# A change to a kernel

A Trainium2 kernel in raw Bass. Each change is traced through the code before it is run; then its result is given, and at the end why.

## The inputs

From the reference program:

~~~python
D_MODEL = 1024
BATCH = 1
SEQ = 1024
DEPTH = 1
N_META = 16
EPS = 1e-6
N_BRANCH = 4
POOL_WINDOWS = (2, 4, 8, 16)
POOL_GROUP = 64
POOL_W = POOL_GROUP * 4
MLA_HEADS = 8
QK_NOPE = 64
QK_ROPE = 32
V_DIM = 64
Q_RANK = 256
KV_RANK = 128
ROPE_THETA = 10000.0
MLA_W = MLA_HEADS * V_DIM
Q_BLOCK = 128
CONF_W = 256
CONF_K = 31
SC_W = 256
SC_K = 3
IN_SPLITS = (POOL_W, POOL_W,
             Q_RANK, KV_RANK, QK_ROPE, MLA_W,
             2 * CONF_W, CONF_W,
             3 * SC_W, SC_W,
             N_BRANCH * D_MODEL)
IN_W = sum(IN_SPLITS)
N_MEM = 256
D_MIX = D_MODEL
ML_HEADS = 4
ML_DH = D_MIX // 2 // ML_HEADS
ML_W = ML_HEADS * ML_DH
ML_CHUNK = 64
CONV_W = 4
FX_HEADS = 8
FX_DH = (D_MIX - ML_W) // FX_HEADS
FX_W = FX_HEADS * FX_DH
X_HEADS = 4
X_DH = D_MODEL // X_HEADS
D_FF = 4 * D_MODEL
IN_SIZES = (2 * ML_W, ML_W, ML_W, ML_HEADS, ML_HEADS, FX_W, FX_W, FX_W, FX_HEADS)
IN_COLS = 4 * ML_W + 2 * ML_HEADS + 3 * FX_W + FX_HEADS
def setup_inputs(seed=0):
    out = dict(first_inputs(seed))
    for name, value in second_inputs(seed + 1).items():
        if name != "x":
            out[name + "_2"] = value
    return out
def setup_inputs(seed=0):
    import zlib
    import numpy as np
    out = dict(_drawn_inputs(seed))
    spreads = {}
    factors = {'gate_bias': 8.0,
     'q_norm_g': 8.0,
     'kv_norm_g': 8.0,
     'conf_dw_b': 4.3,
     'conf_ln_g': 2.965,
     'conf_ln_b': 7.571,
     'ml_conv_b_2': 8.0,
     'ml_b_i_2': 64.0,
     'ml_b_f_2': 42.072,
     'fx_b_f_2': 34.928,
     'ln_x_2': 6.886,
     'ln_mem_2': 4.911}
    for name, (base, spread) in spreads.items():
        noise = np.random.default_rng([zlib.crc32(name.encode()), seed]).standard_normal(out[name].shape)
        drawn = base * np.exp(spread * noise) if base else spread * noise
        out[name] = __import__('jax').numpy.asarray(drawn.astype(out[name].dtype))
    for name, factor in factors.items():
        out[name] = (out[name] * factor).astype(out[name].dtype)
    return out
~~~

## The kernel

This version passes the check below. Parts that the changes do not touch are left out, as marked.

~~~python
from contextlib import ExitStack, contextmanager
import numpy as np
import concourse.bass as bass
from concourse import mybir
F32 = mybir.dt.float32
F32R = mybir.dt.float32r
ALU = mybir.AluOpType
ACT = mybir.ActivationFunctionType
AX = mybir.AxisListType
ds = bass.ds
P = 128
D = 1024
KT = D // P
S = 1024
ST = S // P
# ... lines 16 to 60 left out
GROWS = ("pre", "post", "ln1", "lnx", "lnmem", "ln2", "lnf")
# ... lines 62 to 86 left out
ML_HALVES = [(kind, h, hb) for group in ((("q", 1), ("k", 1), ("o", 0)), (("q", 2), ("k", 2), ("o", 1)), (("q", 3), ("k", 3), ("o", 2)),
                                         (("o", 3),)) for kind, h in group for hb in range(2)]
# ... lines 89 to 138 left out
TILES = (4, 5, 6, 7, 0, 1, 2, 3)
# ... lines 140 to 155 left out
def block_kernel(nc, x_d, meta_d, units_d, blocks_d, vecs_d, grows_d, consts_d, rope_d, poolw_d, mem_d, out_d):
    negm_d = nc.dram_tensor("negm_rows", [4, S], F32, kind="Internal").ap()
    c_d = nc.dram_tensor("c_rows", [8, 2, S], F32, kind="Internal").ap()
    nc_d = nc.dram_tensor("minus_c_rows", [8, 2, S], F32, kind="Internal").ap()
    inv_d = nc.dram_tensor("inverse_rows", [2, ST, P], F32, kind="Internal").ap()
    memh_d = nc.dram_tensor("mem_hi_rows", [P, KT, 256], F32, kind="Internal").ap()
    meml_d = nc.dram_tensor("mem_lo_rows", [P, KT, 256], F32, kind="Internal").ap()
    vops_d = nc.dram_tensor("token_operands", [7, 2, P, 4 * HB], F32, kind="Internal").ap()
    spill_d = nc.dram_tensor("x_spill", [P, ST, D], F32, kind="Internal").ap()
# ... lines 165 to 168 left out
    with ctx:
# ... lines 170 to 198 left out
        def ar(name, offset, shape, dt=F32):
            return at(name, arena_base, offset, shape, dt)
# ... lines 201 to 205 left out
        X = xr("X", 0, [P, ST, D])
        M = xr("M", 0, [P, KT, S])
        mix = xr("mix", 0, [P, KT, S])
        def norm_temps(tag, o):
            return (ar(f"{tag}_g", o, [P, D]), ar(f"{tag}_xn", o + 4096, [P, 2, D]), ar(f"{tag}_sq", o + 12288, [P, D]))
        pre_t = norm_temps("pre", 0)
        meta_x = ar("meta_x", 16384, [P, D])
# ... lines 213 to 247 left out
        c_diag = ar("c_diag", 78592, [P, ST, P])
        sc_c = ar("sc_c", 0, [P, 2, L])
        sc_u = ar("sc_u", 8320, [P, 2, L])
        sc_y = ar("sc_y", 16640, [P, 2, S])
        sc_sil = ar("sc_sil", 24832, [P, 2, S])
        sc_hi = ar("sc_hi", 33024, [P, 2, S], F32R)
        sc_lo = ar("sc_lo", 41216, [P, 2, S], F32R)
        pv = ar("pv", 0, [P, 2, L])
        win_a = ar("win_a", 8320, [P, L])
        win_b = ar("win_b", 12480, [P, L])
        pool_p = ar("pool_p", 16640, [P, 2, S])
        pool_sil = ar("pool_sil", 24832, [P, 2, S])
        pool_hi = ar("pool_hi", 0, [P, 2, S], F32R)
        pool_lo = ar("pool_lo", 8192, [P, 2, S], F32R)
        Y = ar("Y", 0, [P, ST, D])
        post_g = ar("post_g", 33024, [P, D])
        post_sq = ar("post_sq", 37120, [P, HB])
        ln1_t = norm_temps("ln1", 41216)
        ml_v = ar("ml_v", 0, [P, ST, 4, P + 1])
        rows = {nm: ar(f"row_{nm}", 16512 + 4096 * j, [P, S]) for j, nm in
                enumerate(("f", "e", "lf", "b", "u", "m", "one", "t"))}
        qz = ar("qz", 83136, [P, 2, 3 + S])
        ml_hi = (xr("ml_hi0", 16384, [P, 2, S], F32R), ar("ml_hi1", 16512, [P, 2, S], F32R))
        ml_lo = (xr("ml_lo0", 24576, [P, 2, S], F32R), ar("ml_lo1", 24704, [P, 2, S], F32R))
        negm_bc = ar("negm_bc", 32960, [P, S])
        decay = ar("decay", 37056, [P, 2, HB])
        ml_pT = ar("ml_pT", 41152, [P, ST, HB])
        ml_h = ar("ml_h", 57536, [P, ST, P])
        ml_sq = ar("ml_sq", 61632, [P, ST, P])
        decays = (decay, ar("decay2", 91392, [P, 2, HB]))
        dmasks = (ar("dmask", 65728, [P, 2, P]), ar("dmask2", 95488, [P, 2, P]))
        conv = ar("conv", 66752, [P, 2, S])
        fx_vraw = xr("fx_vraw", 16384, [P, 4, ST, P])
        fx_qa, fx_ka = ar("fx_qa", 0, [P, 2, S], F32R), ar("fx_ka", 8192, [P, 2, S], F32R)
        fx_qb, fx_kb = ar("fx_qb", 16384, [P, 2, S], F32R), ar("fx_kb", 24576, [P, 2, S], F32R)
        fx_th, fx_tl = ar("fx_th", 32768, [P, 5, HB], F32R), ar("fx_tl", 43008, [P, 5, HB], F32R)
        fx_p = ar("fx_p", 53248, [P, 2816])
        fx_vs = ar("fx_vs", 64512, [P, 2, ST, P], F32R)
        fx_o = ar("fx_o", 72704, [P, S])
        fx_low = ar("fx_low", 76800, [P, 2, 256])
        fx_ident, fx_future = ar("fx_ident", 78848, [P, P], F32R), ar("fx_future", 79360, [P, P], F32R)
        fx_inv = ar("fx_inv", 79872, [P, S])
        fx_row = ar("fx_row", 83968, [P, 2, P])
        x_kT = ar("x_kT", 88064, [P, KT, 256])
        x_kh, x_kl = ar("x_kh", 0, [P, KT, 256], F32R), ar("x_kl", 88064, [P, KT, 256], F32R)
        x_vh, x_vl = ar("x_vh", 8192, [P, 3, 2, 256], F32R), ar("x_vl", 81920, [P, 3, 2, 256], F32R)
        x_qh, x_ql = ar("x_qh", 32768, [P, 2, S], F32R), ar("x_ql", 40960, [P, 2, S], F32R)
        x_p = ar("x_p", 28672, [P, 4, 256])
        x_th, x_tl = ar("x_th", 49152, [P, 2, S], F32R), ar("x_tl", 57344, [P, 2, S], F32R)
        x_oa, x_ob = ar("x_oa", 16384, [P, 6, HB]), (ar("x_ob0", 0, [P, 3, HB]), ar("x_ob1", 88064, [P, 3, HB]))
        mem_x = ar("mem_x", 74944, [P, 2, D])
        mem_hi = ar("mem_hi", 79872, [P, KT, 256], F32R)
        mem_lo = ar("mem_lo", 88064, [P, KT, 256], F32R)
        mem_hi_x = ar("mem_hi_x", 65536, [P, KT, 256], F32R)
# ... lines 302 to 308 stand in the diff
            return nc.alloc_sbuf_tensor_at(name, list(shape), dt, offset=base + offset)
        a_lo_base = a_base + KT * A_PITCH * 4
        A_raw = nc.alloc_sbuf_tensor_at("A_lo_raw", [P, KT, A_PITCH], F32, offset=a_lo_base)[:, :, A_PITCH - L:A_PITCH]
        def quadrant(a, q):
            k, c = 4 * (q % 2), META + HB * (1 - q // 2)
            return a[:, k:k + 4, c:c + HB]
        ff_raw = [chunk("ff_raw0", w_base, 0), ar("ff_raw1", 81920, [P, 4, HB]), ar("ff_raw2", 32768, [P, 4, HB]),
                  ar("ff_raw3", 40960, [P, 4, HB]), ar("ff_raw4", 49152, [P, 4, HB])]
        ff_wh = [chunk("ff_wh0", w_base, 8192, dt=F32R), ar("ff_wh1", 65536, [P, 4, HB], F32R)]
        ff_wl = [chunk("ff_wl0", w_base, 16384, dt=F32R), ar("ff_wl1", 73728, [P, 4, HB], F32R)]
        Q11, Q12, Q21, Q22 = (ar(f"ff_q{q}", 8192 * j, [P, 4, HB]) for j, q in enumerate((11, 12, 21, 22)))
        Y2 = ar("ff_y2", 57344, [P, 4, HB])
        tok_t2, tok_t3, tok_t1 = ar("tok_t2", 0, [P, 4, HB]), ar("tok_t3", 16384, [P, 4, HB]), ar("tok_t1", 24576, [P, 4, HB])
        tok_t4 = ar("tok_t4", 57344, [P, 4, HB])
        lnf_t = (ar("lnf_g", 90112, [P, D]), ar("lnf_xn", 16384, [P, 2, D]), ar("lnf_sq", 0, [P, D]))
        wo_hi, wo_lo = ar("wo_hi", 57856, [P, 4, 1024], F32R), ar("wo_lo", 74240, [P, 4, 1024], F32R)
        wxo_hi, wxo_lo = ar("wxo_hi", 65536, [P, 4, 1024], F32R), ar("wxo_lo", 32768, [P, 4, 1024], F32R)
        wout_hi, wout_lo = ar("wout_hi", 32768, [P, 4, 1024], F32R), ar("wout_lo", 49152, [P, 4, 1024], F32R)
        mem_hi_a, mem_lo_a = A_hi[:, 4:8, META:META + HB], A_lo[:, 4:8, META:META + HB]
        ps = ctx.enter_context(nc.psum_tensor("ps", [P, 8, HB], F32))
        def pair(k):
            return ps[:, 2 * k:2 * k + 2, :]
        def quad(k):
            return ps[:, 4 * k:4 * k + 4, 0:L // 4]
        def quarters(a):
            return a.rearrange("p (a b) -> p a b", a=4)
        w_landed = [sem("w_landed0"), sem("w_landed1")]
        w_hi_ready, w_lo_ready, unit_done = sem("w_hi_ready"), sem("w_lo_ready"), sem("unit_done")
        settled = sem("settled")
        act_chain, dve_chain = sem("act_chain"), sem("dve_chain")
        consts_in, meta_in, late_in, x_in = sem("consts_in"), sem("meta_in"), sem("late_in"), [sem(f"x_in{c}") for c in range(4)]
        in_evac = sem("in_evac")
        in_evac_v = sem("in_evac_v")
        s_norm = {k: sem(f"norm_{k}") for k in ("g", "std", "xn", "tr", "hi", "lo")}
        NORM = {"pre": (0, 0), "ln1": (9, 16), "lnmem": (17, 32), "lnx": (19, 48), "ln2": (27, 64)}
        STD = {"pre": 0, "ln1": 9, "lnmem": 17, "lnx": 19, "ln2": 27}
        NORM_END = {"pre": 9, "ln1": 17, "lnmem": 19, "lnx": 27, "ln2": 35}
        st_sq, st_col, st_std, st_diag, st_bc, cq_f, cq_h, cq_l = (sem(f"cq_{k}") for k in
            ("sq", "col", "std", "diag", "bc", "f", "h", "l"))
        kr_ready = sem("kr_ready")
        mx = {k: sem(f"mx_{k}") for k in ("fd", "zeros", "q", "k", "meta", "v", "sc", "nm", "p", "t", "ph", "pl", "vh", "vl", "ml", "pv", "o",
                                          "inv", "row", "inv_out", "inv_in", "sil", "si", "g", "hi", "out")}
        fx = {k: sem(f"fx_{k}") for k in ("half", "q_hi", "q_lo", "dup0", "dup1", "sc", "nm", "p", "t", "ph", "pl", "vh", "vl", "pv",
                                          "o", "inv", "row", "inv_out", "inv_in", "out", "ones")}
        mem_moved = sem("mem_moved")
        cz, cln_f, cln_pe, cln_sq, cln_std, cln_diag, cln_n, cln_s, cln_f2, cln_hi, cln_lo = (
            sem(f"conf_{k}") for k in ("z", "conv", "pe", "sq", "std", "diag", "norm", "silu", "prod", "hi", "lo"))
        g_sig, g_mul = sem("gate_sig"), sem("gate_mul")
        GATED = {"mla": 0, "conf": KT, "sc": 2 * KT, "pool": 3 * KT}
        sc_f, sc_h, sc_l = sem("sc_f"), sem("sc_h"), sem("sc_l")
        pl_p, pl_mm, pl_f, pl_h, pl_l = (sem(f"pool_{k}") for k in ("p", "mm", "f", "h", "l"))
        sp_hi, sp_lo = sem("split_hi"), sem("split_lo")
        SPLIT = {"m": 0, "mix": KT, "xo": 2 * KT}
        x_moved = sem("x_moved")
# ... lines 363 to 370 left out
        ff_old = {"bank": ("sc", 64), "sum": ("nm", 64), "act": ("p", 72), "dve": ("pl", 88), "uh": ("ph", 80), "ul": ("o", 32),
                  "us": ("inv", 8), "q11": ("k", 26), "q21": ("v", 8), "q12": ("vh", 24), "q22": ("sil", 8), "add": ("ml", 16),
                  "copy": ("row", 8), "t2": ("q", 16), "t4": ("g", 4), "th": ("hi", 4), "tl": ("out", 4), "wh": ("meta", 2), "wl": ("si", 4)}
        ff = {"g": consts_in} | {k: mx[of] for k, (of, _) in ff_old.items()}
        fb = {"g": 32} | {k: value for k, (_, value) in ff_old.items()}
# ... lines 376 to 381 left out
        def _(sp):
# ... lines 383 to 508 left out
            sp.dma_start(lnf_t[0][:, :], grows_d[6:7, :].to_broadcast([P, D])).then_inc(ff["g"], 16)
# ... lines 510 to 512 left out
            sp.wait_ge(s_norm["lo"], NORM["ln2"][0] + 4)
            token_store(0, 0)
            token_store(1, 1)
            sp.wait_ge(s_norm["lo"], NORM_END["ln2"])
# ... lines 517 to 550 left out
            for o, t in enumerate(TILES):
                sp.wait_ge(s_norm["xn"], NORM_END["ln2"] + o + 1)
# ... lines 553 to 687 left out
        def _(pe):
# ... lines 689 to 1498 left out
            def ln2_tile(o):
                banks_read = {0: ST + 2, 1: ST + 4, 4: ST + 6, 5: ST + 8}.get(o)
                norm_tile("ln2", ln2_t[1], o, LN2_PAIRS[o], (lambda o: pe.wait_ge(sw["w_xo"], banks_read)) if banks_read else None)
            sweep_tiles(n0 + 4, wxo_hi, wxo_lo, A_hi, A_lo, META, lambda o: pe.wait_ge(sw["w_xo"], o + 1),
                        lambda o: ln2_tile(o - 3) if o >= 3 else None)
            def ff_product(n, between=None):
# ... lines 1505 to 1510 left out
                if n == 0:
                    pe.wait_ge(s_norm["lo"], NORM["ln2"][0] + 4)
                elif n == 6:
                    pe.wait_ge(s_norm["lo"], NORM_END["ln2"])
# ... lines 1515 to 1538 left out
        def _(act):
# ... lines 1540 to 1579 left out
            class Norm:
                def __init__(self, name, src, xn_t, dst_hi, order, col, off, pairs=(0, 1), ready=None):
# ... lines 1582 to 1584 left out
                    act.dma_start(xn_t[0][:, :], grows_d[j:j + 1, :].to_broadcast([P, D])).then_inc(s_norm["g"], 16)
                def stats(self):
# ... lines 1587 to 1591 left out
                    fn(stat[:, c + 8:c + 9], stat[:, c:c + 1], ACT.Sqrt, scale=1.0 / D, bias=vec("eps")).then_inc(s_norm["std"], 1)
# ... lines 1593 to 1607 left out
            act.dma_start(pre_t[0][:, :], grows_d[0:1, :].to_broadcast([P, D])).then_inc(s_norm["g"], 16)
# ... lines 1609 to 1618 left out
            fn(stat[0:META, 17:18], stat[0:META, 16:17], ACT.Sqrt, scale=1.0 / D, bias=vec("eps", rows=slice(0, META)))\
                .then_inc(s_norm["std"], 1)
            for t in range(ST + 1):
                if t < ST:
                    act.wait_ge(x_in[t // 2], 16)
                    chain(fn(pre_t[2][:, :], X[:, t, :], ACT.Square, accum_out=stat[:, t:t + 1]))
                    fn(stat[:, 8 + t:9 + t], stat[:, t:t + 1], ACT.Sqrt, scale=1.0 / D, bias=vec("eps")).then_inc(s_norm["std"], 1)
# ... lines 1626 to 1871 left out
            act.dma_start(post_g[:, :], grows_d[1:2, :].to_broadcast([P, D])).then_inc(late_in, 16)
            n0 = FIRST["w_o"]
            def take_y(hb, o, t):
# ... lines 1875 to 1878 left out
                if hb:
                    fn(stat[:, 24 + t:25 + t], stat[:, c:c + 1], ACT.Sqrt, scale=1.0 / D, bias=stat[:, 16 + t:17 + t])\
# ... lines 1881 to 1953 left out
            def ml_take(m):
                kind, h, hb = ML_HALVES[m]
# ... lines 1956 to 1960 left out
                if kind == "o":
                    fn(mix[:, h, cols], ps[:, 4 + m % 2, :], ACT.Sigmoid).then_inc(ml["z"], 1)
                else:
                    u = "qk".index(kind)
# ... lines 1965 to 2226 left out
            ln2 = Norm("ln2", lambda t: X[:, t, :], ln2_t, A_hi, TILES, 0, META, LN2_PAIRS,
                       ready=lambda o: act.wait_ge(sw["w_xo"], ST + o + 1))
            def ln2_high(o):
                t, pr = TILES[o], LN2_PAIRS[o]
                act.wait_ge(s_norm["tr"], NORM["ln2"][0] + o + 1)
# ... lines 2232 to 2238 left out
            for o in range(ST):
                if o >= 4:
                    ln2_high(o - 4)
                ln2.stats()
            def token_high(i):
                slot, src = ((2, tok_t2), (0, tok_t1), (1, tok_t3), (2, tok_t4))[i]
                if i == 0:
                    act.wait_ge(ff["t2"], fb["t2"] + 4)
                else:
                    act.wait_ge(ff_out[slot], OUT_BASE + 32)
                    act.wait_ge(ff["bank"], fb["bank"] + 4 * i)
                if i >= 2:
                    act.wait_ge(ff["t4"], fb["t4"] + 2)
                fn(quadrant(A_hi, slot), src[:, :, :], ACT.Copy).then_inc(ff["th"], 1)
# ... lines 2253 to 2265 left out
                    act.wait_ge(ff["bank"], fb["bank"] + 4 * n + b + 1)
                    if n == 1 and b == 0:
                        act.wait_ge(ff["t4"], fb["t4"] + 1)
                        act.wait_ge(ff["tl"], fb["tl"] + 1)
                    fn(Q11[:, b, :], ps[:, bank, :], ACT.Relu).then_inc(ff["act"], 1)
                    act.wait_ge(ff["act"], fb["act"] + ff_act_evac(n, b))
                    square(Q11, b, "q11")
                elif j == 3:
                    act.wait_ge(ff["bank"], fb["bank"] + 4 * n + b + 1)
                    if b == 0:
                        act.wait_ge(*((ff["ul"], fb["ul"] + 14 * g) if g else (ff["tl"], fb["tl"] + 2)))
                    fn(Q22[:, b, :], ps[:, bank, :], ACT.Identity).then_inc(ff["act"], 1)
                else:
                    q, count = ((Q21, "q21"), (Q12, "q12"))[j - 5]
                    act.wait_ge(ff["dve"], fb["dve"] + ff_dve_evac(n, b))
                    chain(fn(q[:, b, :], q[:, b, :], ACT.Relu))
                    square(q, b, count)
            def square_22(g):
                for e in range(2):
                    part = slice(2 * e, 2 * e + 2)
                    act.wait_ge(ff["add"], fb["add"] + 2 * g + e + 1)
                    chain(fn(Q22[:, part, :], Q22[:, part, :], ACT.Relu))
                    square(Q22, part, "q22")
            def square_high(g, j):
                n = 14 * g + 7 + j
                slot = ff_slot(n)
                act.wait_ge(ff["bank"], fb["bank"] + 4 * (n - 4) + 4)
                if n < 11:
                    act.wait_ge(ff_out[slot], OUT_BASE + (32 if slot == 3 else 64))
                src = (Q11, Q21, quadrant(A_raw, slot), Q12, Q11, Q21, Q22)[j]
                for e in range(2):
                    part = slice(2 * e, 2 * e + 2)
                    if j == 0:
                        act.wait_ge(ff["q11"], fb["q11"] + 4 * g + 4)
                    elif j == 1:
                        act.wait_ge(ff["q21"], fb["q21"] + 4 * g + 2 * e + 2)
                    elif j == 6:
                        act.wait_ge(ff["q22"], fb["q22"] + 2 * g + 2)
                    else:
                        act.wait_ge(ff["us"], fb["us"] + 8 * g + {2: (2, 5), 3: (7, 8), 4: (1, 4), 5: (3, 6)}[j][e])
                    fn(quadrant(A_hi, slot)[:, part, :], src[:, part, :], ACT.Copy).then_inc(ff["uh"], 1)
            ff_high(1)
            for o in range(4, ST):
                ln2_high(o)
            for n in range(FF_N):
                m, j, g = n // 7, n % 7, n // 14
                if n and n + 1 < FF_N:
                    ff_high(n + 1)
                if n:
                    ff_take(n - 1, 3)
                if m % 2 == 0 and j == 4:
                    square_high(g, 0)
                if m % 2 == 0 and j == 5:
                    square_22(g)
                if m % 2 == 0 and j == 6:
# ... lines 2321 to 2329 stand in the diff
                if o == 4:
                    act.wait_ge(ff["sum"], fb["sum"] + 8 * FF_GROUPS + 3)
                act.wait_ge(ff["dve"], fb["dve"] + ff_dve_evac(FF_N - 2 + o // 4, o % 4))
                chain(fn(lnf_t[2][:, :], X[:, t, :], ACT.Square, accum_out=stat[:, t:t + 1]))
                fn(stat[:, 8 + t:9 + t], stat[:, t:t + 1], ACT.Sqrt, scale=1.0 / D, bias=vec("eps")).then_inc(s_norm["std"], 1)
        @block.vector
        def _(dve):
            chain = Chain(dve, dve_chain)
            v = nc.vector
            class Norm:
                def __init__(self, name, src, xn_t, dst_hi, dst_lo, order, col, off, pairs=(0, 1)):
                    self.name, self.src, self.t, self.hi, self.lo = name, src, xn_t, dst_hi, dst_lo
                    self.order, self.col, self.off, self.pairs = order, col, off, pairs
                    self.c0, self.g0 = NORM[name]
                    self.next = 0
                def xn(self):
                    o, c = self.next, self.col + 8 + self.next
                    self.next += 1
                    if o == 0:
                        dve.wait_ge(s_norm["g"], self.g0 + 16)
                    dve.wait_ge(s_norm["std"], STD[self.name] + o + 1)
                    chain(v.reciprocal(stat[:, c:c + 1], stat[:, c:c + 1]))
                    if o >= 2:
                        dve.wait_ge(s_norm["tr"], self.c0 + o - 1)
                    v.scalar_tensor_tensor(self.t[1][:, o % 2, :], self.src(self.order[o]), stat[:, c:c + 1], self.t[0][:, :],
                                           ALU.mult, ALU.mult).then_inc(s_norm["xn"], 1)
                def low(self, o):
                    dve.wait_ge(s_norm["hi"], self.c0 + o + 1)
                    cols = slice(self.off + self.order[o] * P, self.off + (self.order[o] + 1) * P)
                    v.tensor_tensor(self.lo[:, :, cols], pair(self.pairs[o % len(self.pairs)]).rearrange("p a (b c) -> p (a b) c", c=P),
                                    self.hi[:, :, cols].bitcast(F32), ALU.subtract).then_inc(s_norm["lo"], 1)
                def run(self):
                    if self.next == 0:
                        self.xn()
                    for o in range(len(self.order)):
                        if self.next < len(self.order) and self.next <= o + 1:
                            self.xn()
                        self.low(o)
            dve.wait_ge(s_norm["g"], 16)
            g, xn, _ = pre_t
            for t in range(-1, ST):
                if t < 0:
                    dve.wait_ge(s_norm["std"], 1)
                    chain(v.reciprocal(stat[0:META, 17:18], stat[0:META, 17:18]))
                    v.scalar_tensor_tensor(xn[0:META, 0, :], meta_x[0:META, :], stat[0:META, 17:18], g[0:META, :],
                                           ALU.mult, ALU.mult).then_inc(s_norm["xn"], 1)
                nt = t + 1
                if nt < ST:
                    dve.wait_ge(s_norm["std"], nt + 2)
                    chain(v.reciprocal(stat[:, 8 + nt:9 + nt], stat[:, 8 + nt:9 + nt]))
                    if nt >= 1:
                        dve.wait_ge(s_norm["tr"], nt)
                    v.scalar_tensor_tensor(xn[:, (nt + 1) % 2, :], X[:, nt, :], stat[:, 8 + nt:9 + nt], g[:, :],
                                           ALU.mult, ALU.mult).then_inc(s_norm["xn"], 1)
# ... lines 2384 to 2550 left out
            def gates(b, first, kind, before_last=None):
# ... lines 2552 to 2555 left out
                def four_tiles(i):
                    for h in range(2):
# ... lines 2558 to 2571 left out
                        if kind == "conv":
# ... lines 2573 to 2578 left out
                if before_last is None:
                    with dve.Fori(0, KT // 4) as i, chain.loop(i, KT // 4, {"conv": 24, "add": 4}[kind]):
# ... lines 2581 to 2664 left out
            chain(v.tensor_scalar(stat[:, 16:24], stat[:, 0:8], 1.0 / D, EPS, ALU.mult, ALU.add))
# ... lines 2666 to 2923 left out
                v.scalar_tensor_tensor(x_ql[:, dt, xa_tokens(f)], ps[:, 4 + m % 2, :], 0.0625, x_qh[:, dt, xa_tokens(f)].bitcast(F32),
                                       ALU.mult, ALU.subtract).then_inc(xa["lo"], 1)
            def xweights(g):
                c = g % 8
                dve.wait_ge(xa["sc"], g + 1)
                v.tensor_reduce(stat[:, 64 + c:65 + c], ps[:, g % 2, 0:256], AX.X, ALU.max, negate=True).then_inc(xa["nm"], 1)
                dve.wait_ge(xa["p"], g + 1)
                chain(v.reciprocal(stat[:, 80 + c:81 + c], stat[:, 80 + c:81 + c]))
                v.tensor_scalar(x_p[:, g % 4, :], x_p[:, g % 4, :], stat[:, 80 + c:81 + c], None, ALU.mult).then_inc(xa["pn"], 1)
            def xturned_low(g):
                b = xa_block(g)
                dve.wait_ge(xa["th"], g + 1)
                v.tensor_tensor(x_tl[:, :, b * P:(b + 1) * P], ps[:, 2 + g % 2, 0:256].rearrange("p (a b) -> p a b", b=P),
                                x_th[:, :, b * P:(b + 1) * P].bitcast(F32), ALU.subtract).then_inc(xa["tl"], 1)
            def xsplit_low(x):
                k, f = XA_SPLITS[x]
                dve.wait_ge(sp_hi, SPLIT["xo"] + x + 1)
                cols = xa_tokens(f, META)
                v.tensor_tensor(A_lo[:, k, cols], ps[:, k, :], A_hi[:, k, cols].bitcast(F32), ALU.subtract)\
                    .then_inc(sp_lo, 1)
            for m in range(3):
                xq_low(m)
            xweights(0)
            for g in range(32):
                h, t = g // 8, g % 8
                if t % 2 == 0 and g and 4 * h + 2 + t // 2 < XA_HALVES:
                    xq_low(4 * h + 2 + t // 2)
                if (h, t) == (3, 6):
                    dve.wait_ge(xa["hi"], 3 + XA_HALVES + 1)
                    v.tensor_tensor(x_vl[:, 0, :, :], ps[:, 4:6, 0:256], x_vh[:, 0, :, :].bitcast(F32), ALU.subtract).then_inc(xa["lo"], 1)
                if g < 31:
                    xweights(g + 1)
                xturned_low(g)
            dve.wait_ge(sp_lo, SPLIT["xo"] + 12)
            for x in range(12, 16):
                xsplit_low(x)
            ln2 = Norm("ln2", lambda t: X[:, t, :], ln2_t, A_hi, A_lo, TILES, 0, META, LN2_PAIRS)
            residual("w_xo", 0, 0, FIRST["w_xo"] + 3)
            def ln2_low(o):
                if o < 4:
                    ln2.low(o)
                    return
                pr, part = LN2_PAIRS[o], slice((o - 4) * P, (o - 3) * P)
                low, high = (ps[:, 2 * pr + e, :].rearrange("p (b c) -> p b c", c=P) for e in range(2))
                dve.wait_ge(s_norm["hi"], NORM["ln2"][0] + o + 1)
                chain(v.tensor_tensor(tok_t1[:, :, part], low, tok_t1[:, :, part], ALU.subtract))
                v.tensor_tensor(tok_t3[:, :, part], high, tok_t3[:, :, part], ALU.subtract)
                v.tensor_tensor(tok_t2[:, :, part], high, tok_t1[:, :, part], ALU.subtract).then_inc(ff["t2"], 1)
                cols = slice(META + TILES[o] * P, META + (TILES[o] + 1) * P)
                v.tensor_tensor(A_lo[:, 4:8, cols], high, A_hi[:, 4:8, cols].bitcast(F32), ALU.subtract).then_inc(s_norm["lo"], 1)
            def ln2_steps(o):
                if o:
                    ln2.xn()
                if 3 <= o < ST - 1:
# ... lines 2978 to 2985 stand in the diff
                left = m % 2 == 0
                if role == "c":
                    dve.wait_ge(ff_landed[r["c"]], 16 * ff_landings(m, "c"))
                    other = "a" if left else "d"
                    dve.wait_ge(ff_landed[r[other]], 16 * ff_landings(m, other))
                    ins = v.tensor_tensor(c, a if left else d, c, ALU.subtract)
                elif role == "e":
                    other = "d" if left else "a"
                    dve.wait_ge(ff_landed[r[other]], 16 * ff_landings(m, other))
                    if m:
                        dve.wait_ge(ff["wl"], fb["wl"] + 14 * m)
                    dve.wait_ge(ff["sum"], fb["sum"] + 4 * m + 1)
                    ins = v.tensor_tensor(e, d, c, ALU.subtract) if left else v.tensor_tensor(e, c, a, ALU.add)
                elif role == "a":
                    dve.wait_ge(ff["wl"], fb["wl"] + 2 * (7 * m + 1))
                    dve.wait_ge(ff["sum"], fb["sum"] + 4 * m + 2)
                    ins = v.tensor_tensor(a, e, a, ALU.add) if left else v.tensor_tensor(a, d, e, ALU.subtract)
                else:
                    dve.wait_ge(ff["wl"], fb["wl"] + 2 * (7 * m + 2))
                    ins = v.tensor_tensor(b, b, e, ALU.subtract)
                ins.then_inc(ff["sum"], 1)
            def token_low(i):
                slot, src = ((2, tok_t2), (0, tok_t1), (1, tok_t3), (2, tok_t4))[i]
                dve.wait_ge(ff["th"], fb["th"] + i + 1)
                v.tensor_tensor(quadrant(A_lo, slot), src[:, :, :], quadrant(A_hi, slot).bitcast(F32), ALU.subtract).then_inc(ff["tl"], 1)
            def square_low(g, j):
                slot = ff_slot(14 * g + 7 + j)
                src = (Q11, Q21, quadrant(A_raw, slot), Q12, Q11, Q21, Q22)[j]
                for e in range(2):
                    part = slice(2 * e, 2 * e + 2)
                    dve.wait_ge(ff["uh"], fb["uh"] + 2 * (7 * g + j) + e + 1)
                    if j == 2:
                        dve.wait_ge(ff["us"], fb["us"] + 8 * g + 3 * e + 3)
                    v.tensor_tensor(quadrant(A_lo, slot)[:, part, :], src[:, part, :], quadrant(A_hi, slot)[:, part, :].bitcast(F32),
                                    ALU.subtract).then_inc(ff["ul"], 1)
            def square_sum(g, kind, e):
                n, part, us = 14 * g + 9, slice(2 * e, 2 * e + 2), fb["us"] + 8 * g
                s2 = quadrant(A_raw, ff_slot(n))
                if kind == "s3":
                    dve.wait_ge(ff["q11"], fb["q11"] + 4 * g + 4)
                    dve.wait_ge(ff["q12"], fb["q12"] + 4 * g + 2 * e + 2)
                    dve.wait_ge(ff["ul"], fb["ul"] + 14 * g + 2)
                    ins = v.tensor_tensor(Q11[:, part, :], Q11[:, part, :], Q12[:, part, :], ALU.subtract)
                elif kind == "s2":
                    dve.wait_ge(ff["us"], us + 3 * e + 1)
                    dve.wait_ge(ff["q22"], fb["q22"] + 2 * g + 2)
                    dve.wait_ge(ff["bank"], fb["bank"] + 4 * (n - 4) + 4)
                    if n < 11:
                        dve.wait_ge(ff_out[ff_slot(n)], OUT_BASE + (32 if ff_slot(n) == 3 else 64))
                    ins = v.tensor_tensor(s2[:, part, :], Q22[:, part, :], Q11[:, part, :], ALU.subtract)
                elif kind == "s4":
                    dve.wait_ge(ff["us"], us + 3 * e + 2)
                    dve.wait_ge(ff["ul"], fb["ul"] + 14 * g + 2 + e + 1)
                    ins = v.tensor_tensor(Q21[:, part, :], Q21[:, part, :], s2[:, part, :], ALU.subtract)
                else:
                    dve.wait_ge(ff["us"], us + 3 * e + 1)
                    ins = v.tensor_tensor(Q12[:, part, :], Q12[:, part, :], Q22[:, part, :], ALU.add)
                ins.then_inc(ff["us"], 1)
            def ff_add(n, b):
                m, j, g = n // 7, n % 7, n // 14
                bank = ps[:, 4 * FF_HALF[m % 2][j] + b, :]
                dve.wait_ge(ff["bank"], fb["bank"] + 4 * n + b + 1)
                if m % 2 == 0:
                    if j == 2:
                        dve.wait_ge(ff["act"], fb["act"] + ff_act_evac(n - 2, b))
                        ins = v.tensor_tensor(Q12[:, b, :], bank, Q12[:, b, :], ALU.add)
                    elif j == 4:
                        dve.wait_ge(ff["act"], fb["act"] + ff_act_evac(n - 1, b))
                        ins = v.tensor_tensor(Q22[:, b, :], bank, Q22[:, b, :], ALU.add)
                    elif j == 5:
                        dve.wait_ge(ff["dve"], fb["dve"] + ff_dve_evac(n - 3, b))
                        if g and b == 0:
                            dve.wait_ge(ff["ul"], fb["ul"] + 2 * (7 * (g - 1) + 6))
                        ins = v.tensor_tensor(Q21[:, b, :], bank, Q12[:, b, :], ALU.add)
                    else:
                        dve.wait_ge(ff["add"], fb["add"] + 2 * g + 2)
                        dve.wait_ge(ff["dve"], fb["dve"] + ff_dve_evac(n - 1, b))
                        ins = v.tensor_tensor(Q12[:, b, :], bank, Q12[:, b, :], ALU.add)
                elif j in (0, 2):
                    if g == 0 and j == 0:
                        if b == 0:
                            dve.wait_ge(ff["tl"], fb["tl"] + 4)
                        ins = v.tensor_copy(Y2[:, b, :], bank)
                    else:
                        dve.wait_ge(ff["dve"], fb["dve"] + ff_dve_evac(n - 2 if j else n - 12, b))
                        ins = v.tensor_tensor(Y2[:, b, :], bank, Y2[:, b, :], ALU.add)
                else:
                    t, c = {1: (4, 0), 3: (0, 1), 4: (0, 1), 5: (4, 1), 6: (0, 0)}[j]
                    x = X[:, t + b, c * HB:(c + 1) * HB]
                    if j == 4:
                        dve.wait_ge(ff["dve"], fb["dve"] + ff_dve_evac(n - 1, b))
                    elif n >= FF_N - 2:
                        dve.wait_ge(ff["sum"], fb["sum"] + 8 * FF_GROUPS + (1 if j == 5 else 2))
                    ins = v.tensor_tensor(x, bank, x, ALU.add)
                ins.then_inc(ff["dve"], 1)
            def ff_add_22(g):
                for e in range(2):
                    part = slice(2 * e, 2 * e + 2)
                    dve.wait_ge(ff["dve"], fb["dve"] + ff_dve_evac(14 * g + 4, 2 * e + 1))
                    v.tensor_tensor(Q22[:, part, :], Q22[:, part, :], Q12[:, part, :], ALU.add).then_inc(ff["add"], 1)
            def ff_final(i):
                t, c = ((4, 1), (0, 0), (0, 1))[i]
# ... lines 3088 to 3099 stand in the diff
                t = TILES[o]
                if o == 0:
                    dve.wait_ge(ff["g"], fb["g"] + 16)
                dve.wait_ge(s_norm["std"], NORM_END["ln2"] + o + 1)
                chain(v.reciprocal(stat[:, 8 + t:9 + t], stat[:, 8 + t:9 + t]))
                if o >= 2:
                    dve.wait_ge(lf_st[o % 2], LF_BASE + 16 * (o // 2))
                v.scalar_tensor_tensor(lnf_t[1][:, o % 2, :], X[:, t, :], stat[:, 8 + t:9 + t], lnf_t[0][:, :],
                                       ALU.mult, ALU.mult).then_inc(s_norm["xn"], 1)
            for n in range(FF_N):
                m, j, g = n // 7, n % 7, n // 14
                taken = m % 2 == 1 or j in (2, 4, 5, 6)
                if j == 0:
                    ff_sum(m, "a")
                if j == (1 if m % 2 == 0 else 2):
                    ff_sum(m, "b")
                if n == FF_N - 1:
                    for o in range(2):
                        last_norm(o)
                    for b in range(4):
                        ff_add(n, b)
                        for o in ((2,), (3, 4), (5,), (6, 7))[b]:
                            last_norm(o)
                    break
                first, second = m % 2 == 0, m % 2 == 1
# ... lines 3125 to 3138 stand in the diff
                if taken:
                    ff_add(n, 1)
# ... lines 3141 to 3146 stand in the diff
                if n == FF_N - 4:
                    ff_final(0)
                if n == FF_N - 3:
# ... lines 3150 to 3156 stand in the diff
                        square_sum(g, kind, 0)
                if taken:
                    ff_add(n, 3)
                if m % 2 == 0 and j == 4:
                    ff_add_22(g)
                if n == FF_N - 3:
                    ff_final(2)
def _units(i):
    w_in, w2 = i["w_in"][0], i["w_in_2"][0]
    out = np.zeros((UNITS, P, 1024), np.float32)
    at = [0]
    def put(*parts):
        c = 0
        for a in parts:
            a = a.reshape(P, -1)
            out[at[0], :, c:c + a.shape[1]] = a
            c += a.shape[1]
        at[0] += 1
    def tile(w, c, m=P):
        k = w.shape[0] // P
        return np.ascontiguousarray(w[:, c:c + m].reshape(k, P, m).transpose(1, 0, 2)).reshape(P, k * m)
    def placed(w, groups):
        k = w.shape[0] // P
        a = np.zeros((P, k, P), w.dtype)
        for place, cols in groups:
            a[:, :, place:place + len(cols)] = w[:, cols].reshape(k, P, len(cols)).transpose(1, 0, 2)
        return a.reshape(P, k * P)
    def slabs(w, kp, c):
        return np.ascontiguousarray(w[256 * kp:256 * kp + 256, c:c + HB].reshape(2, P, HB).transpose(1, 0, 2)).reshape(P, 1024)
    def halves(w):
        for hb in range(2):
            for kp in range(4):
                put(slabs(w, kp, hb * HB))
    off = {}
    c = 0
    for nm, w in (("pv", 256), ("pg", 256), ("cq", 256), ("ckv", 128), ("kr", 32), ("mg", 512), ("cu", 512), ("cg", 256),
                  ("sbcx", 768), ("sg", 256), ("gl", 4096)):
        off[nm] = c
        c += w
    o2 = {}
    c = 0
    for nm, w in (("mlqk", 1024), ("mlv", 512), ("mlo", 512), ("mli", 4), ("mlf", 4), ("fxq", 512), ("fxk", 512),
                  ("fxv", 512), ("fxf", 8)):
        o2[nm] = c
        c += w
    r = np.arange
    put(tile(w_in, off["cq"]))
    put(tile(w_in, off["cq"] + P))
    put(tile(w_in, off["ckv"]))
    swap = np.concatenate([r(16, 32), r(0, 16)])
    put(placed(w_in, [(64, off["kr"] + r(32)), (96, off["kr"] + swap)]))
    w_uq, w_ukv = i["w_uq"][0], i["w_ukv"][0]
    put(*(w_ukv[:, 128 * h + o:128 * h + o + 64] for o in (0, 64) for h in range(HEADS)))
    for pr in range(4):
# ... lines 3211 to 3220 left out
    def gate_units(branch, w_out):
        for j in range(0, KT, 2):
            for e in (j, j + 1):
                put(tile(w_in, off["gl"] + branch * D + e * P))
# ... lines 3225 to 3255 left out
    def value_columns(h):
        for a in range(2):
            w = w_xkv[HB * a:HB * a + HB, D + 256 * h:D + 256 * h + 256]
# ... lines 3259 to 3267 left out
def _ffn_blocks(i):
    ff1, ff2 = i["w_ff1_2"][0], i["w_ff2_2"][0]
    out = np.zeros((8 * FF_GROUPS, P, 4, HB), np.float32)
    for g in range(FF_GROUPS):
        w1, w2 = ff1[:, g * D:(g + 1) * D], ff2[g * D:(g + 1) * D]
# ... lines 3273 to 3319 left out
def kernel(**inputs):
# ... lines 3321 to 3341 left out
    args = [nc.dram_tensor(f"in_{k}", a.shape, F32, kind="ExternalInput").ap() for k, a in arrays.items()]
    out = nc.dram_tensor("out", (S, D), F32, kind="ExternalOutput").ap()
    block_kernel(nc, *args, out)
    r = run_bass_kernel_spmd(nc, [{f"in_{k}": a for k, a in arrays.items()}], core_ids=[0])
    return r.results[0]["out"].reshape(1, S, D)
~~~

## The check

Each version is built for the chip and then run in the instruction-level simulator with its race detector on. The run must end, and the outputs must be finite and agree with the reference within bounds. A version can fail by a data race, a semaphore race, a deadlock, NaN or inf, wrong values, a read of memory that it has not written, or a refusal by the build. The simulator fills memory that was never written with NaN and refuses most reads of bytes that still belong to an earlier tile.

## Change 1, to the kernel above

~~~diff
--- before.py
+++ after.py
@@ -302,7 +302,7 @@
         mem_lo_x = ar("mem_lo_x", 73728, [P, KT, 256], F32R)
         mem_t_ = (ar("lnmem_g", 69888, [P, D]), mem_x, ar("lnmem_sq", 61696, [P, D]))
         lnx_t = norm_temps("lnx", 16384)
-        ln2_t = norm_temps("ln2", 49152)
+        ln2_t = (ar("ln2_g", 53248, [P, D]), ar("ln2_xn", 57344, [P, 2, D]), ar("ln2_sq", 49152, [P, D]))
         def xa_out(k, f):
             return x_ob[k % 2][:, k // 2, :] if f else x_oa[:, k, :]
         def chunk(name, base, offset, shape=(P, 4, HB), dt=F32):
@@ -2321,9 +2321,11 @@
                     square_high(g, 1)
                 if m % 2 == 1 and j <= 4:
                     square_high(g, j + 2)
+                if n == 1:
+                    token_high(0)
                 for b in range(3):
                     ff_take(n, b)
-                if n < 4:
+                if 1 <= n < 4:
                     token_high(n)
             act.wait_ge(ff["ul"], fb["ul"] + 2 * 7 * FF_GROUPS)
             for o, t in enumerate(TILES):
@@ -2978,8 +2980,6 @@
                     ln2_low(o - 3)
             residual("w_xo", 0, 1, FIRST["w_xo"] + 7, then=ln2_steps)
             ln2.xn()
-            for o in range(4, ST):
-                ln2_low(o)
             def ff_sum(m, role):
                 r = FF_RAW[m]
                 a, b, c, d, e = (ff_raw[r[x]][:, :, :] for x in "abcde")
@@ -3088,12 +3088,17 @@
                 x = X[:, t:t + 4, c * HB:(c + 1) * HB]
                 dve.wait_ge(ff["dve"], fb["dve"] + ff_dve_evac(FF_N - 3 if i == 2 else FF_N - 5, 3))
                 v.tensor_tensor(x, x, Y2[:, :, :], ALU.add).then_inc(ff["sum"], 1)
+            ln2_low(4)
+            ln2_low(5)
             dve.wait_ge(sw["w_xo"], 2 * ST)
-            dve.wait_ge(ff["t2"], fb["t2"] + 4)
             ff_sum(0, "c")
             ff_sum(0, "e")
+            ln2_low(6)
+            ln2_low(7)
+            dve.wait_ge(ff["t2"], fb["t2"] + 4)
             hi_21, lo_21 = (quadrant(a, 1).bitcast(F32) for a in (A_hi, A_lo))
             v.tensor_tensor(tok_t4[:, :, :], hi_21, tok_t2[:, :, :], ALU.subtract).then_inc(ff["t4"], 1)
+            token_low(0)
             dve.wait_ge(ff["t4"], fb["t4"] + 1)
             v.tensor_tensor(tok_t4[:, :, :], tok_t4[:, :, :], lo_21, ALU.add).then_inc(ff["t4"], 1)
             def last_norm(o):
@@ -3125,14 +3130,15 @@
                 if j == 6 and m + 1 < 2 * FF_GROUPS:
                     ff_sum(m + 1, "e")
                 if second and j == 0:
-                    for kind in ("s3", "s2", "s4"):
-                        square_sum(g, kind, 1)
+                    square_sum(g, "s3", 1)
                 if second and 2 <= j <= 5:
                     square_low(g, j + 1)
                 if taken:
                     ff_add(n, 0)
                 if first and j == 4:
                     square_low(g, 0)
+                if second and j == 0:
+                    square_sum(g, "s2", 1)
                 if second and j == 1:
                     for e in range(2):
                         square_sum(g, "s1", e)
@@ -3141,6 +3147,7 @@
                 if first and j == 6:
                     square_low(g, 1)
                 if second and j == 0:
+                    square_sum(g, "s4", 1)
                     square_low(g, 2)
                 if j == 5 and m + 1 < 2 * FF_GROUPS:
                     ff_sum(m + 1, "c")
@@ -3150,7 +3157,7 @@
                     ff_final(1)
                 if taken:
                     ff_add(n, 2)
-                if n < 4:
+                if 1 <= n < 4:
                     token_low(n)
                 if first and j == 6:
                     for kind in ("s3", "s2", "s4"):
~~~

### Trace

1. The hunks in order.
   - `ln2_t`: `ln2_sq` now at 49152..53248, `ln2_g` at 53248..57344, `ln2_xn` at 57344..65536. Before, g was at 49152, xn at 53248 and sq at 61440. The span is the same.
   - ACT loop: `token_high(0)` moves from the end of trip n=0 to trip n=1, before `ff_take(1, b)`. It touches A_hi quadrant 2, `t2`, `th`.
   - DVE: the `ln2_low(4..7)` loop after `ln2.xn()` is removed.
   - DVE: `ln2_low(4)`, `ln2_low(5)`, wait on `sw`, sums c and e, `ln2_low(6)`, `ln2_low(7)`, wait on `t2`, first t4, `token_low(0)`, second t4.
   - DVE trip 7/21/...: `square_sum` e=1 is spread out: s3, add 0, s2, add 1, s4, `square_low(g, 2)`.
   - DVE: `token_low(n)` runs only for n=1..3.

2. Layout against earlier contents. `x_th` is 49152..57344 and `x_tl` is 57344..65536. The first write to `ln2_sq` follows ACT's `ready`, `sw["w_xo"]` at ST+1, hence after the attention and half the output sweep. `xn(0)` waits for std and so follows the same event. Does the DMA of g into `x_th[:, 1, :]`, formerly into `x_th[:, 0, :]`, have its guard? The guard lies in lines left out. Both halves of `x_th` are written by the same `xturned` step, so a guard on a whole step covers either. No printed line contradicts this.

3. Layout against later contents. `tok_t4` and `Y2` are 57344..65536 and now cover both xn slots. PE's transposes read xn. The first t4 comes after `ln2_low(7)`, which waits `s_norm["hi"]` for o=7. That needs `ln2_high(7)`, which waits `s_norm["tr"]` at +8. Every transpose has finished, so this closes. `Y2` is first written at n=7, after `tl` +4.

4. `ff_raw4` is 49152..57344 and now covers sq and g. If a sum writes it before `ln2_low(6)`, is anything still live there? ACT's squares end before the std increments, and `xn(7)` waits for the eighth. The reads of g are DVE's own earlier `xn` instructions, and sum e's wait for sum +1, the increment of a later DVE instruction, covers them. In the old layout xn slot 0 lay there and PE's transpose of o=6 would have been at risk; the new layout removes that overlap. If SP loads the slot instead, a guard that was right for g still covers g, and std is implied by xn.

5. Sums c and e before lows 6 and 7. `ff_sum(0, "c")` waits for c and a landed; `"e"` waits for d and sum +1. Raw 2 and 3 overlie `wxo_lo` (32768..49152); the retained `sw["w_xo"] >= 2 * ST` stands before both. Could that wait hang on lows 6 and 7? PE's `banks_read` waits on ST+2..ST+8 while `residual` evacuates, so the count tracks the banks DVE's `residual` has read. `residual(..., 1, ...)` is finished in program order before this point. Closed.

6. Could the landing itself depend on low 7? SP waits `s_norm["lo"] >= NORM_END["ln2"]` after two token stores. If the first load of c or d were issued behind that wait, DVE would wait on it while SP waited on DVE. The loads are in lines left out. The printed order has the lnf g load, three unseen lines, then the wait for +4, then the stores, then the wait for the end, so there is room ahead of it. This remains an open risk, not a finding.

7. ACT before the lows: `ff_high(1)` precedes `ln2_high(4..7)`. It could not wait on a sum in the passing order, where all sums came after those lows. Making the sums earlier cannot hurt it. ACT's highs 6 and 7 need only `tr`, and PE needs `xn` and lows 4 and 5, all issued by DVE beforehand. Lows 4 to 7 keep their order, so the `t2` and `lo` counts read the same.

8. The new blocking point: DVE sits in `token_low(0)` (needs `th` +1) before `ff_sum(0, "a")`, which is sum +3. ACT reaches `token_high(0)` only after takes (0,0..2), then `ff_high(2)` and `ff_take(0, 3)`. Does `ff_high(2)` need sum +3? Its body is left out, so the roles are derived.
   - `"a"` waits wl for one product and `"b"` for two, so products 0 and 1 use raw a and b.
   - `token_high(3)` reuses slot 2 after `bank` +12, so product 2 is the reader of slot 2, which holds `tok_t2`.
   - `tok_t2` is high minus t1, the double difference. Its weight partner in the seven-product scheme is the double sum e = d - (a - c), sum +2.
   - t1 pairs with c, t3 with the changed a, t4 with d, and quadrant 3 with the changed b.

   So `ff_high(2)` needs sum +2, given before the block. Product 0 needs `s_norm["lo"]` +4, also given. The first `ff_add` is at n=2, and the takes of product 0 wait only for `bank`, so none of them waits for DVE. The cycle does not form.

9. ACT at n=1: `ff_take(1, 0)` waits `t4` +1 and `tl` +1 before writing Q11, which shares bytes 0..8192 with `tok_t2`. `token_high(0)` now stands just before it and gives `th` +1; DVE gives t4 +1, then tl +1. Had `token_high(0)` stood after the takes of n=1, this would hang; it does not. The first t4 and `token_low(0)` are DVE's readers of `tok_t2`, and both are waited for. `token_high(0)` itself waits `t2` +4.

10. Quadrants. `quadrant(A_hi, 2)` is k 0..3, columns of tokens 0..511. `ln2_low` for o>=4 fills only k 4..7 there, so product 0 does not need it and the later write harms nothing. The second t4 reads `lo_21`, quadrant 1. The low write to it is `token_low(2)`, behind `token_high(2)`, which waits t4 +2 at n=2. DVE issues that second t4 right after `token_low(0)`. Y or t4 bytes are not read early: i=3 also waits t4 +2. `th` and `tl` still run i=0,1,2,3 once each.

11. Square sums, g=0, n=7. `us` order stays 1..3 for e=0 at n=6, then s3=4, s2=5, s4=6, then s1=7,8. s2 waits us +4 and s4 waits us +5 and ul +4, the latter given by `square_low(0, 1)` at n=6. ACT's `square_high(0, 2)` waits us +5 for its second part. DVE now first needs `bank` 29 in `ff_add(7, 0)`. Product 7 uses square 0 and weights from `ff_high(7)`, both issued on ACT before `square_high(0, 2)`, and `square_low(0, 0)` was done at n=4. `ff_take(6, 3)` also stands earlier on ACT. s4 after add 1 needs bank 30 likewise; nothing in product 7 needs S2 or S4.

12. Data of the same sums: s2 writes A_raw and reads Q22 and Q11; s4 writes Q21; adds 0 and 1 write Y2. The sets are disjoint. `square_low(0, 2)` waits us +3 and +6 and follows s4. Products 9 and later read these after their own high and low counts. For g>0 `ff_add` waits on evacuation n-12, already past. The `dve` count keeps its order since the sums increment `us`.

13. Weighing. No race or cycle follows from printed lines. The open points are the place of the first landings on SP (step 6) and the unseen body of `ff_high` (step 8), either of which would give a hang. The riskiest new access is DVE's early write of sum e, possibly over the ln2 buffers; it closes through `dve.wait_ge(s_norm["std"], ...)` in `xn` and the moved `ln2_xn`. The riskiest wait is `token_low(0)`, closed by `token_high(0)` standing before `ff_take(1, 0)`. The forecast is a pass, with a hang as the main alternative.

Verdict before the run: it passes the check (chance of passing: 83 in 100).

### Result

The version passed the check. It also gave the right result on a Trainium2 chip.

## Why change 1 passed

A near version failed with a data race:

~~~text
RaceCondition: Single-core race (core 0)
WRITE(ff_raw4_185) without proper synchronization with prior op READ(ln2_xn_178) which is PE instruction #10292, but this WRITE is only synchronized with PE instructions through #10279.
Prior Instruction I-12404 :  PE Matmult wait:S[norm_lo]>=32 out=[dt.float32@ps_set:[[4096, 128], [1, 128]]] in=[dt.float32@consts_set:[[512, 128], [1, 128]], dt.float32@ln2_xn_178_set:[[2048, 128], [1, 128]]] start_tensor_calc=True stop_tensor_calc=True is_transpose=True tile_size=(128, 128) tile_position=(0, 0) 
[cut]
~~~

From that version to this one:

~~~diff
--- before.py
+++ after.py
@@ -303,5 +303,5 @@
         mem_t_ = (ar("lnmem_g", 69888, [P, D]), mem_x, ar("lnmem_sq", 61696, [P, D]))
         lnx_t = norm_temps("lnx", 16384)
-        ln2_t = norm_temps("ln2", 49152)
+        ln2_t = (ar("ln2_g", 53248, [P, D]), ar("ln2_xn", 57344, [P, 2, D]), ar("ln2_sq", 49152, [P, D]))
         def xa_out(k, f):
             return x_ob[k % 2][:, k // 2, :] if f else x_oa[:, k, :]
~~~

The change lets `ff_sum(0, "c")` and `ff_sum(0, "e")` run before `ln2_low(6)` and `ln2_low(7)`. `ff_raw4` covers 49152..57344. With `norm_temps("ln2", 49152)`, xn slot 0 is 53248..57344, inside it.

At that point DVE has waited in `xn()` for tile 7 only for `s_norm["tr"]` at `self.c0 + o - 1`, six transposed tiles. Low 5 gives the same count. Tile 6's transposes from slot 0 are not covered.

The near run reports this: a WRITE of `ff_raw4` against a PE transpose reading `ln2_xn`, ordered only through PE #10279. That transpose waits for `norm_lo` 32, which is 27 + 5. The writer is likely sum e and the tile likely o = 6; the message names neither, and `FF_RAW` is left out.

In the kernel before the change, the loop `for o in range(4, ST): ln2_low(o)` stood before the sums and waited through `hi` for every transpose.

The new `ln2_t` puts xn at 57344..65536, outside `ff_raw4`. Only sq and g remain under it. The squares end before the std counts that `xn()` waits for, and g is read by DVE's own earlier instructions, which the wait for `sum` +1 in `ff_sum(0, "e")` covers. `tok_t4` now covers xn but is written after `ln2_low(7)`. The deciding rule, that a write must be ordered after another engine's reads of the same bytes, comes from the message.

The trace in hindsight. The forecast was right. Step 4 decided it: it found that xn slot 0 lay in `ff_raw4` in the old layout, put PE's transpose of o=6 at risk there, and saw that the new offsets remove the overlap. Step 3 closed the new overlap with `tok_t4`. One side remark of step 8 is false: it pairs t1 with c and t3 with the changed a. In the printed sums the changed a is e + a = c + d and the changed c is a - c, and in the seven-product scheme t1 goes with the changed a and t3 with the changed c. Its conclusion for `ff_high(2)`, which rests on t2 with e, is not touched. Steps 2, 6 and 8 rested on left-out lines: the guard of the g load, the place of the first landings on SP, and the body of `ff_high`, whose operand roles step 8 derived rather than read. The pass settles in the simulator that none of these hangs or races; the right result on the chip agrees.

To carry over. When writes to a reused buffer move ahead of steps whose waits covered another engine's reads, work out the count still waited for at the new place and compare byte ranges with what that engine may still be reading.
